# A change to a kernel

A Trainium2 kernel in Tile. Each change is traced through the code before it is run; then its result is given, and at the end why.

## The inputs

From the reference program:

~~~python
D_MODEL = 1024
BATCH = 1
SEQ = 512
DEPTH = 2
CTX_LEN = 256
GRID_W = 64
N_EVEN = (DEPTH + 1) // 2
N_ODD = DEPTH // 2
EPS = 1e-6
RET_HEADS = 4
RET_HEAD_DIM = D_MODEL // 8
RET_W = RET_HEADS * RET_HEAD_DIM
RET_CHUNK = 128
ROPE_BASE = 10000.0
ROPE_PAIRS = (RET_HEAD_DIM // 8, 3 * RET_HEAD_DIM // 16, 3 * RET_HEAD_DIM // 16)
CONV_CH = D_MODEL // 2
CONV_K = 31
EVEN_IN = 4 * RET_W + 2 * CONV_CH
EVEN_MIX = RET_W + CONV_CH
POOL_CH = D_MODEL // 2
POOL_WINDOWS = (2, 4, 8, 16)
POOL_GROUPS = len(POOL_WINDOWS)
POOL_GC = POOL_CH // POOL_GROUPS
SG_CH = D_MODEL // 2
SG_GROUPS = 4
SG_GC = SG_CH // SG_GROUPS
SG_CHUNK = 128
ODD_IN = POOL_CH + 2 * SG_CH
ODD_MIX = POOL_CH + SG_CH
D_FF = ((8 * D_MODEL // 3 + 255) // 256) * 256
kernel_name = 'hybrid_retention_conformer_pool_gmlp_prefix_dit'
_first_inputs = setup_inputs
_narrow_inputs = setup_inputs
~~~

The reference program's inputs, by name, type and shape:

~~~text
x: float32 [1, 512, 1024]
c: float32 [1, 1024]
ctx: float32 [1, 256, 1024]
c_ctx: float32 [1024]
ada_w: float32 [2, 1024, 6144]
ada_b: float32 [2, 6144]
norm_w: float32 [2, 2, 1024]
even_w_in: float32 [1, 1024, 3072]
even_w_out: float32 [1, 1024, 1024]
ret_decay_logit: float32 [1, 2, 4]
conv_dw_w: float32 [1, 31, 512]
conv_ln_w: float32 [1, 512]
conv_ln_b: float32 [1, 512]
odd_w_in: float32 [1, 1024, 1536]
odd_w_out: float32 [1, 1024, 1024]
pool_w: float32 [1, 4, 128, 128]
pool_scale: float32 [1, 512]
sg_ln_w: float32 [1, 512]
sg_ln_b: float32 [1, 512]
sg_w: float32 [1, 4, 128, 128]
sg_b: float32 [1, 4, 128]
ffn_w_gate: float32 [2, 1024, 2816]
ffn_w_up: float32 [2, 1024, 2816]
ffn_w_down: float32 [2, 2816, 1024]
final_norm_w: float32 [1024]
~~~

## The kernel

This version passes the check below. Parts that the changes do not touch are left out, as marked.

~~~python
from contextlib import ExitStack
import numpy as np
import concourse.bass as bass
import concourse.tile as tile
from concourse import mybir
from concourse._compat import with_exitstack
F32 = mybir.dt.float32
F32R = mybir.dt.float32r
BF16 = mybir.dt.bfloat16
AF = mybir.ActivationFunctionType
ALU = mybir.AluOpType
P = 128
D = 1024
KD = 8
T = 512
C = 256
NH = 4
CONV_K = 31
DFF = 2816
EPS = 1e-6
WINDOWS = (2, 4, 8, 16)
GRID_W = 64
# ... lines 23 to 29 stand in the diff
Q_AT = (5, 6, 6, 7)
Q_REST = (0.1, 0.1, 0.2, 0.2)
G_AT = (12.0, 17.0, 22.0, 27.0)
CTX_AT = (30.0, 34.0) + tuple(43.0 + 1.8 * i for i in range(8))
# ... lines 34 to 40 stand in the diff
AR_BUFS = 3
ADA_AHEAD = 6
PUT_DMA = range(4, 8)
WAYS = ((19, None), (20, "slots"), (21, "slots"), (22, "f"), (23, None))
R0_AT = 4.0
PREP_D = ((0, 1), (0, 4), (1, 4))
N0 = 5
PREP = 0.6
ADA_AT = 3
BANKS_G = 6
WAY_V = ("slots", "slots", None, None)
WAY_F = ("extra", None, "slots", None)
PREP_V = ((1, 6),)
PREP_F = ((1, 6),)
PREPARED = 3
AT_ONCE = 4
LATE = 2
SIDE = 5
SIDE_FIRST = 1
SIDE_EACH = 2
SIDE_STEP = 3.5
LATE_STEP = 2
COLD = 3.0
# ... lines 64 to 72 stand in the diff
V_CLW = 136
V_CLB = 140
V_PSC = 144
V_CW = 148
V_N = 272
K_ID = 0
K_EDGE = 128
K_LW = 154
K_N = 160
def edge_cols():
    cols = []
    for w in WINDOWS:
        left = w // 2
# ... lines 86 to 125 left out
class Plan:
    INTO = {"PE": 0.29, "DVE": 0.13, "ACT": 0.13, "POOL": 0.2, "DMA": 1.4}
    def __init__(self):
# ... lines 129 to 131 left out
        self.filler = []
        self.lead = 0.3
        self.table = None
        self.before = {}
    def begin(self):
# ... lines 137 to 141 left out
        self.read = {}
        self.begun = set()
# ... lines 144 to 155 left out
    def run(self, eng, us, ins, out):
# ... lines 157 to 168 left out
        self.begun.add(out.name)
        for i in ins:
            self.read[i.name] = end
    def at(self, when, step):
        self.agenda.append((when, step))
        self.agenda.sort(key=lambda e: e[0])
    def poll(self):
        self.inside = True
        while self.agenda and self.agenda[0][0] <= self.now:
            self.agenda.pop(0)[1]()
        while self.filler and self.free["DVE"] <= self.now + self.lead:
            self.filler.pop(0)[1]()
# ... lines 181 to 185 left out
    def until(self, done):
        n = 0
        while not done():
# ... lines 189 to 191 left out
    def spawn(self, steps):
        def step():
            wait = next(steps, None)
# ... lines 195 to 199 left out
    def main(self, start, out):
        if self.on and not self.inside:
            b = self.before.get(out.name) if out is not None else None
            if b in self.begun:
# ... lines 204 to 210 left out
def trunk_kernel(ctx: ExitStack, tc: tile.TileContext, A, out: bass.AP):
    nc = tc.nc
    const = ctx.enter_context(tc.tile_pool(name="const", bufs=1))
    xres = ctx.enter_context(tc.tile_pool(name="xres", bufs=1))
    wraw = ctx.enter_context(tc.tile_pool(name="wraw", bufs=4))
    whl = ctx.enter_context(tc.tile_pool(name="whl", bufs=5))
    act = ctx.enter_context(tc.tile_pool(name="act", bufs=ACT_SLOTS))
# ... lines 218 to 227 left out
    def bank(kind="g"):
        b = banks[kind].pop(0)
        banks[kind].append(b)
        t = psum.tile([P, 512], F32, name=nm("p" + kind), tag=f"p{b}")
        plan.before[t.name], held[b] = held[b], t.name
        return t
    def by_use(bs):
        return sorted(bs, key=lambda b: plan.read.get(held[b], 1e9 if held[b] in plan.begun else 0.0))
# ... lines 236 to 244 left out
        def f(**kw):
            latest[0] = op(**kw).ins
            us = fixed + kw["in0"].free_size() / 945
            dve[0] += us
            plan.run("DVE", us, [v for n, v in kw.items() if hasattr(v, "free_size") and n != "out"], kw["out"])
        return f
    def pooled(op):
        def f(**kw):
            op(**kw)
            us = 0.35 if "in0" in kw and "in1" not in kw else 0.3 + 0.165 * kw["out"].free_size()
            plan.run("POOL", us, [v for n, v in kw.items() if hasattr(v, "free_size") and n != "out"], kw["out"])
# ... lines 256 to 271 left out
        nc.tensor.matmul(ps, L, R, start=start, stop=stop)
# ... lines 273 to 280 left out
    STT = noted(nc.vector.scalar_tensor_tensor, 0.12)
    GTS = pooled(nc.gpsimd.tensor_scalar)
    GTT = pooled(nc.gpsimd.tensor_tensor)
    vec = const.tile([P, V_N], F32, name="vec")
    kst = const.tile([P, K_N], F32, name="kst")
    lgz = const.tile([P, 8], F32, name="lgz")
    nc.scalar.dma_start(out=lgz, in_=A["ret_decay_logit"].partition_broadcast(P))
    ident = kst[:, K_ID:K_ID + P]
    ones = const.tile([P, P], F32, name="ones")
    nc.vector.memset(ones, 1.0)
    mhalf = const.tile([P, 4], F32, name="mhalf")
    nc.vector.memset(mhalf, -0.5)
    eps = const.tile([P, 1], F32, name="eps")
# ... lines 294 to 300 stand in the diff
        nc.sync.dma_start(out=x, in_=A["xT"][k * P:(k + 1) * P, :])
        xT.append(x)
    nc.sync.dma_start(out=kst, in_=A["kst"])
    cbx = const.tile([P, D], F32, name="cbx")
    filler = []
    pace = {"rate": 0.0, "due": 0.0, "place": False, "lead": LEAD}
    def place(piece):
        at = latest[0]
        if pace["place"]:
            with tc.issue_after(at):
                piece()
        else:
            piece()
        latest[0] = at
    agenda = []
    def tick(us):
# ... lines 317 to 319 left out
        while agenda and agenda[0][0] <= pe[0]:
            agenda.pop(0)[1]()
        if pace["rate"] is None:
            dve[0] = max(dve[0], pe[0] - 0.3)
            while filler and dve[0] + filler[0][0] <= pe[0] + pace["lead"]:
                place(filler.pop(0)[1])
        elif filler:
            pace["due"] += us * pace["rate"]
            while filler and pace["due"] >= filler[0][0]:
                cost, piece = filler.pop(0)
                pace["due"] -= cost
                place(piece)
        else:
            pace["due"] = 0.0
    def at(when, *steps):
        agenda.extend(zip(when, steps))
        agenda.sort(key=lambda e: e[0])
    def flush():
        while agenda:
            agenda.pop(0)[1]()
    def drain(keep=0):
        while len(filler) > keep:
            place(filler.pop(0)[1])
    def low_part(lo, src, hi, name):
        def steps():
# ... lines 345 to 355 left out
        if plan.on:
            plan.spawn(steps())
        else:
            list(steps())
    def split_w(raw, cols, name, pool=None):
        hi = (pool or whl).tile([P, 1024], F32R, name=nm("wh"), tag="wh")
        lo = (pool or whl).tile([P, 1024], F32R, name=nm("wl"), tag="wl")
        ACT(out=hi[:, :cols], in_=raw, func=AF.Copy)
        low_part(lo[:, :cols], raw, hi[:, :cols], name)
        return hi, lo
    def load_w(w, k0, kn, c0, cn, name=None):
        per = 1024 // cn
        res = []
        with tc.high_priority(offset=AHEAD):
            for a in range(0, kn, per):
                n = min(kn - a, per)
                raw = wraw.tile([P, 1024], F32, name=nm("raw"), tag="raw")
                r0 = (k0 + a) * P
                nc.sync.dma_start(out=raw[:, :n * cn].rearrange("p (k c) -> p k c", c=cn),
                                  in_=w[r0:r0 + n * P, c0:c0 + cn].rearrange("(k p) c -> p k c", p=P))
                with ExitStack() as behind:
                    for ins in gate:
                        behind.enter_context(tc.issue_after(ins))
                    hi, lo = split_w(raw[:, :n * cn], n * cn, name)
                for k in range(n):
                    s = slice(k * cn, (k + 1) * cn)
# ... lines 382 to 384 left out
    def feeder(order):
        raw = []
        W = {o[3]: [] for o in order}
        todo = list(order)
        def fetch():
            if len(raw) < len(order):
                w, r0, c0 = order[len(raw)][:3]
                r = wraw.tile([P, 1024], F32, name=nm("raw"), tag="raw")
                with tc.high_priority(offset=AHEAD):
                    nc.sync.dma_start(out=r.rearrange("p (k c) -> p k c", c=512),
                                      in_=w[r0:r0 + 2 * P, c0:c0 + 512].rearrange("(k p) c -> p k c", p=P))
                raw.append(r)
        def prepare():
            n = len(order) - len(todo)
            name, way = todo.pop(0)[3:]
            if way == "slots":
                W[name] += [split(raw[n][:, :T], name='f'), split(raw[n][:, T:], name='f')]
            else:
# ... lines 403 to 405 left out
                hi, lo = split_w(raw[n], 1024, way, pool)
# ... lines 407 to 409 left out
    def mm1(ps, L, R, first, last):
        MM(ps, L, R, start=first, stop=last)
# ... lines 412 to 418 left out
    def mm3(ps, L, R, first, last):
        (lh, ll), (rh, rl) = L, R
        MM(ps, lh, rl, start=first, stop=False)
        MM(ps, lh, rh, start=False, stop=False)
        MM(ps, ll, rh, start=False, stop=last)
# ... lines 424 to 426 left out
    def paired(tiles, operands, after=lambda k: None):
        for a in range(0, len(tiles), 2):
            ps = [bank() for _ in range(2)]
# ... lines 430 to 435 left out
    def gemm(w, kn, c0, ntile, rhs, evac, k0=0, name=None):
        cn = ntile * P
        per = 1024 // cn
        ps = [bank() for _ in range(ntile)]
        for ka in range(0, kn, per):
            kb = min(kn, ka + per)
            W = load_w(w, k0 + ka, kb - ka, c0, cn, name)
            for i in range(ntile):
                for k in range(ka, kb):
                    hi, lo = W[k - ka]
                    s = slice(i * P, (i + 1) * P)
                    mm3(ps[i], (hi[:, s], lo[:, s]), rhs[k], k == 0, k == kn - 1)
        for i in range(ntile):
            evac(i, ps[i])
    def gemm_acc(w, k0, kn, rhs, gate, name=None):
        for half in range(2):
            def ev(i, ps):
                d = half * 4 + i
                STT(out=xT[d], in0=ps, scalar=gate[:, d:d + 1], in1=xT[d], op0=ALU.mult, op1=ALU.add)
            gemm(w, kn, half * 512, 4, rhs, ev, k0, name)
    def rstd_diag(ss, mean_scale):
        n = ss.shape[1]
        nt = n // P
        p4 = bank("m")
        for j in range(nt):
            MM(p4[:, j:j + 1], ss[:, j * P:(j + 1) * P], ones[:, 0:1], start=True, stop=True)
        v = sm(4, "v")[:, :nt]
        TS(out=v, in0=p4[:, :nt], scalar1=mean_scale, scalar2=EPS, op0=ALU.mult, op1=ALU.add)
        r = sm(4, "r")
        GTT(out=r[:, :nt], in0=v, in1=mhalf[:, :nt], op=ALU.pow)
        dg = slot()
        for j in range(nt):
# ... lines 468 to 473 left out
    def sumsq(tiles):
        n = tiles[0].shape[1]
        sums = []
        for t in tiles:
            q = slot()[:, :n]
            ACT(out=q, in_=t, func=AF.Square)
            if len(sums) == 2:
                TT(out=q, in0=sums.pop(0), in1=q, op=ALU.add)
# ... lines 482 to 484 left out
    def norm_half(c, sums, scales, h, ready):
# ... lines 486 to 489 left out
        nt = n // P
        for j in range(nt):
            MM(p4[:, j:j + 1], total[:, j * P:(j + 1) * P], ones[:, 0:1], start=True, stop=True)
        yield [p4[:, :nt]]
        v = sm(4, "v")[:, :nt]
        TS(out=v, in0=p4[:, :nt], scalar1=1.0 / D, scalar2=EPS, op0=ALU.mult, op1=ALU.add)
        r = sm(4, "r")
        GTT(out=r[:, :nt], in0=v, in1=mhalf[:, :nt], op=ALU.pow)
        yield [r[:, :nt]]
        a, s = scales()
        dg = slot()[:, :n]
        for j in range(nt):
# ... lines 502 to 506 left out
        def sub():
            k, kw = late.pop(0)
            STT(**kw)
            ready.append(k)
        for k in range(KD):
# ... lines 512 to 514 left out
            STT(out=t, in0=xT[k][:, c], scalar=a[:, k:k + 1], in1=pb, op0=ALU.mult, op1=ALU.mult)
# ... lines 516 to 526 left out
    def residuals(last, finish, prep=(), at_once=AT_ONCE, end=False):
# ... lines 528 to 530 left out
        def residual(d, i, ps, put, sums):
            yield [ps]
            put()
# ... lines 534 to 544 left out
            if switch[0]:
                ACT(out=first, in_=q[:, :4], func=switch.pop())
# ... lines 547 to 553 left out
            if sums:
                TT(out=q, in0=sums.pop(), in1=q, op=ALU.add)
# ... lines 556 to 559 left out
        for i, c in enumerate(HALVES):
            sums = []
            d = 0
            while d < KD:
                m = at_once if i == d == 0 else 1
                for j, (ps, put) in enumerate(last(range(d, d + m), c)):
                    plan.spawn(residual(d + j, i, ps, put, sums))
                    for _ in range(prep.count((i, d + j))):
# ... lines 568 to 571 left out
    def bridge(last, scales, head, prepare, prep, at_once=AT_ONCE):
        h = [(slot(F32R), slot(F32R)) for _ in range(KD)]
        ready = [[], []]
        prepare_next[0] = prepare
        residuals(last, lambda i, sums: norm_half(HALVES[i], sums, scales, h, ready[i]), prep, at_once)
        for i, c in enumerate(HALVES):
# ... lines 578 to 580 left out
    def put_of(d, ps, c, gate):
        return lambda: STT(out=xT[d][:, c], in0=ps, scalar=gate[:, d:d + 1], in1=xT[d][:, c],
                           op0=ALU.mult, op1=ALU.add)
    def last_of(W, rhs, gate):
        def last(ds, c):
            ps = [bank()[:, :256] for _ in ds]
# ... lines 587 to 590 left out
        return last
    def cross(W, rhs, gate, order, scales, head, prep, func, end=lambda: None):
        drain()
        V, fetch, prepare = feeder(order)
        for _ in order:
            fetch()
        for _ in range(PREPARED):
# ... lines 598 to 607 left out
    def gate_half(W, sg):
        def head(c, h):
            ps = [bank() for _ in range(4)]
            late = LATE if c.start else 0
            for k in range(KD):
                yield k
                for i in range(4):
                    for j in range(k + 1) if i == 3 and k == late else (k,) if i < 3 or k > late else ():
                        mm3(ps[i][:, :256], cols_of(W[j], i), (h[j][0][:, c], h[j][1][:, c]), j == 0, j == KD - 1)
            for i in range(4):
                ACT(out=sg[i][:, c], in_=ps[i][:, :256], func=AF.Silu)
        return head
    def scale_vec(scale, l, i):
        a = const.tile([P, KD], F32, name=nm("av"))
        o = V_NORM + (2 * l + i) * 8
        STT(out=a, in0=scale, scalar=1.0, in1=vec[:, o:o + 8], op0=ALU.add, op1=ALU.mult)
# ... lines 624 to 631 stand in the diff
        mods[(l, m)] = md
        def piece(d):
            def f():
                raw = araw[0].tile([P, D], F32, name=nm("ar"), tag="ar", bufs=AR_BUFS)
                r0 = m * D + d * P
                nc.sync.dma_start(out=raw, in_=A["ada_wT"][l, r0:r0 + P, :])
                row_dot(raw, cbx, acc[:, d:d + 1])
                if d == KD - 1:
                    o = V_ADAB + 48 * l + 8 * m
                    TT(out=md, in0=acc, in1=vec[:, o:o + 8], op=ALU.add)
            return f
        return [(1.2, piece(d)) for d in range(KD)]
    def ada_row(pool, which):
        raw = pool.tile([P, D], F32, name=nm("ar"), tag="ar")
        todo = [(l, m, d) for l, m in which for d in range(KD)]
        accs = {}
        for l, m in which:
            accs[(l, m)] = const.tile([P, KD], F32, name=nm("acc"))
            mods[(l, m)] = const.tile([P, KD], F32, name=nm("mod"))
        def load(n):
            if n < len(todo):
                l, m, d = todo[n]
                nc.sync.dma_start(out=raw, in_=A["ada_wT"][l, m * D + d * P:m * D + (d + 1) * P, :])
        def piece(n, l, m, d):
            def f():
                row_dot(raw, cbx, accs[(l, m)][:, d:d + 1])
                load(n + 1)
                if d == KD - 1:
                    o = V_ADAB + 48 * l + 8 * m
                    TT(out=mods[(l, m)], in0=accs[(l, m)], in1=vec[:, o:o + 8], op=ALU.add)
            return f
        return lambda: load(0), [(1.2, piece(n, *t)) for n, t in enumerate(todo)]
    def ada_ahead(which, n_ar):
        accs = {m: const.tile([P, KD, 2], F32, name=nm("acc")) for m in which}
        raws = {}
        todo = [(m, d) for m in which for d in range(KD)]
        for m in which:
            mods[(0, m)] = const.tile([P, KD], F32, name=nm("mod"))
        def load():
            if len(raws) == len(todo):
                return
            m, d = todo[len(raws)]
            w = A["ada_wT"][0, m * D + d * P:m * D + (d + 1) * P, :]
            if len(raws) < n_ar:
                raw = araw[0].tile([P, D], F32, name=nm("ar"), tag="ar", bufs=AR_BUFS)
                nc.sync.dma_start(out=raw, in_=w)
                raws[(m, d)] = raw[:, :T], raw[:, T:]
            else:
                raws[(m, d)] = slot(), slot()
                for i, raw in enumerate(raws[(m, d)]):
                    nc.sync.dma_start(out=raw, in_=w[:, i * T:(i + 1) * T])
        def piece(m, d, i):
            def f():
                row_dot(raws[(m, d)][i], cbx[:, i * T:(i + 1) * T], accs[m][:, d, i:i + 1])
                if i:
                    load()
                if i and d == KD - 1:
                    acc = accs[m]
                    TT(out=mods[(0, m)], in0=acc[:, :, 0], in1=acc[:, :, 1], op=ALU.add)
                    o = V_ADAB + 8 * m
                    TT(out=mods[(0, m)], in0=mods[(0, m)], in1=vec[:, o:o + 8], op=ALU.add)
            return f
# ... lines 694 to 699 stand in the diff
                if k < HOLD:
                    raw = pool.tile([P, D], F32, name=nm("ar"), tag="ar", bufs=START_BUFS)
                else:
                    raw = whl.tile([P, D], F32, name=nm("ar"), tag=("wh", "wl")[m])
                r0 = m * D + k * P
                nc.sync.dma_start(out=raw, in_=A["ada_wT"][0, r0:r0 + P, :])
                raws.append(raw)
            return raws
        crow = []
        for i in range(2):
            cr = pool.tile([P, D], F32, name=nm("ar"), tag="ar", bufs=START_BUFS)
            nc.gpsimd.dma_start(out=cr[0:1, :], in_=A["c2"][i:i + 1, :])
            crow.append(cr)
        raws = []
        wrs = []
        def load_wr(k):
            wr = wraw.tile([P, D], F32, name=nm("raw"), tag="raw")
            nc.sync.dma_start(out=wr, in_=w_in[k * P:(k + 1) * P, 2048:3072])
            wrs.append(wr)
        cacc = const.tile([P, 2, KD], F32, name="cacc")
        acol = const.tile([P, KD], F32, name="acol")
        xacc = const.tile([P, 2, KD], F32, name="xacc")
        adab = vec[:, V_ADAB:V_ADAB + 16].rearrange("p (m d) -> p m d", m=2)
        cbc = pool.tile([P, D], F32, name="cbc")
        hx = []
        def warm(n, rhs):
            ps = bank()
            for _ in range(n):
# ... lines 728 to 734 left out
        def dots(k, m):
            row_dot(raws[k][m], cbx, xacc[:, m, k:k + 1], last=False)
        def cols(k):
            TT(out=xacc[:, :, k:k + 1], in0=xacc[:, :, k:k + 1], in1=adab[:, :, k:k + 1], op=ALU.add)
            STT(out=acol[:, k:k + 1], in0=xacc[:, 1, k:k + 1], scalar=1.0, in1=vec[:, V_NORM + k:V_NORM + k + 1],
# ... lines 740 to 752 left out
        def q_load():
            wr = wraw.tile([P, 1024], F32, name=nm("raw"), tag="raw")
            r0 = 2 * len(q_raw) * P
            nc.sync.dma_start(out=wr.rearrange("p (k c) -> p k c", c=512),
                              in_=w_in[r0:r0 + 2 * P, 0:512].rearrange("(k p) c -> p k c", p=P))
# ... lines 758 to 764 left out
        lg = const.tile([P, 8], F32, name="lg")
# ... lines 766 to 771 left out
        for k in range(KD):
# ... lines 773 to 775 left out
            if len(sums) == 2:
                TT(out=q, in0=sums.pop(0), in1=q, op=ALU.add)
            sums.append(q)
            if k == 0:
# ... lines 780 to 796 left out
                nlg = const.tile([P, 8], F32, name="nlg")
# ... lines 798 to 808 left out
        TS(out=v, in0=p4[:, :4], scalar1=1.0 / D, scalar2=EPS, op0=ALU.mult, op1=ALU.add)
# ... lines 810 to 826 left out
        ps = [bank() for _ in range(8)]
        ps = ps[4:] + ps[:4]
        for k in range(KD):
# ... lines 830 to 833 left out
            else:
                W = [(wh[0], lo_of(wrs[k][:, :T], wh[0]))]
            t = slot()
            if k == 0:
                STT(out=t, in0=xT[k], scalar=acol[:, k:k + 1], in1=pb, op0=ALU.mult, op1=ALU.mult)
# ... lines 839 to 844 left out
            if k:
                W = [(wh[0], lo_of(wrs[k][:, :T], wh[0]))]
# ... lines 847 to 854 left out
            if k == 0:
                tl = slot(F32R)
                STT(out=tl, in0=t, scalar=xacc[:, 0, k:k + 1], in1=th.bitcast(F32), op0=ALU.add, op1=ALU.subtract)
                hx.append((th, tl))
            else:
                hx.append((th, lo_of(t, th)))
            if k == 0:
                dots(1, 0)
            for i in (4, 5, 6, 7, 0, 1, 2, 3):
                hi, lo = W[i // 4]
                s = slice((i % 4) * P, (i % 4 + 1) * P)
                mm3(ps[i], (hi[:, s], lo[:, s]), hx[k], k == 0, k == KD - 1)
# ... lines 867 to 871 left out
            for _ in range(Q_AT.count(k)):
# ... lines 873 to 877 left out
        for _ in range(N0):
            ctx_cols.pop(0)[1]()
# ... lines 880 to 888 left out
        return hx, us, ctx_cols, cacc, lg, nlg, Wq
    def even_mix(dpool, hx, us, ctx_cols, cacc, lg, nlg, Wq):
# ... lines 891 to 896 left out
        order = [(w_in, 2 * b * P, c0, name, name) for c0, name in ((1536, "g"), (512, "k"), (1024, "v")) for b in range(4)]
        order += [(w_out, 2 * (b + o) * P, c0, name, name)
                  for o, name in ((0, "r"), (2, "c")) for c0 in (0, 512) for b in range(2)]
# ... lines 900 to 903 left out
        for _ in range(2):
# ... lines 905 to 916 left out
        def tap(i, n):
            def f():
                j = order_j[n]
                wcol = cwc[:, i * CONV_K + j:i * CONV_K + j + 1]
                o, src = span(j)
                if n == 0:
                    cv[i] = slot()
                    ACT(out=cv[i], in_=us[i], func=AF.Copy, scale=wcol)
                else:
                    STT(out=cv[i][:, o], in0=us[i][:, src], scalar=wcol, in1=cv[i][:, o], op0=ALU.mult, op1=ALU.add)
            return f
        rope_x = [slot() for _ in range(2)]
# ... lines 929 to 947 left out
        filler.extend(ctx_cols)
        taps = [(0.65, tap(i, j)) for j in range(CONV_K) for i in range(1, 4)]
        late = [(0.65, tap(0, j)) for j in range(CONV_K - SIDE)]
        for n, piece in enumerate(late):
            taps.insert(LATE_STEP * n, piece)
        for n, piece in enumerate(ada(0, 2)):
            taps.insert(20 + n * (ADA_AT + 1), piece)
        filler.extend(taps)
# ... lines 956 to 965 left out
        def ctx_diag():
            cdg.append(rstd_diag(css[0], 1.0 / D))
# ... lines 968 to 971 left out
        ac = const.tile([P, KD], F32, name="ac")
        def ctx_mod(k):
            if k == 0:
                STT(out=ac, in0=cacc[:, 1, :], scalar=1.0, in1=vec[:, V_NORM:V_NORM + 8], op0=ALU.add, op1=ALU.mult)
# ... lines 976 to 984 left out
        for i, ps in paired(range(NH), lambda i, k: (cols_of(Wq[k], i), hx[k])):
# ... lines 986 to 991 left out
        ps = [bank() for _ in range(4)]
        prepare()
        for ka in range(0, KD, 2):
            for i in range(4):
                for k in (ka, ka + 1):
                    mm3(ps[i], cols_of(W["g"][k], i), hx[k], k == 0, k == KD - 1)
            after(ka + 1)
        for i in range(4):
            ev_g(i, ps[i])
        lw = const.tile([P, 2, 2, 4], F32, name="lw")
        xb = const.tile([P, 4], F32, name="xb")
# ... lines 1003 to 1012 left out
        for i, ps in paired(range(NH), lambda i, k: (cols_of(W["k"][k], i), hx[k])):
            kx.append(rope(ps, T, rope_x[0], rope_x[1]))
        kc = []
        for j, ps in paired(range(2), lambda j, k: (cols_of(hc[k], j), W["k"][k]), lambda k: k < KD - 1 and after(k)):
# ... lines 1017 to 1028 left out
        for j, ps in paired(range(2), lambda j, k: (cols_of(hc[k], j), W["v"][k])):
            vd = [slot() for _ in range(2)]
# ... lines 1031 to 1048 left out
        def decay(h):
# ... lines 1050 to 1052 left out
            STT(out=t2[:, mid], in0=lin[:, mid], scalar=lg[:, h:h + 1], in1=t2[:, mid], op0=ALU.mult, op1=ALU.min)
# ... lines 1054 to 1072 left out
        done = [0]
        def freed(k):
            done[0] += 1
            if done[0] > KD:
                after(k)
        for j, ps in paired(range(4), lambda j, k: (cols_of(hx[k], j), W["v"][k]), freed):
# ... lines 1079 to 1102 left out
        def conv_norm():
# ... lines 1104 to 1112 left out
            for i in range(4):
                t = slot()
                STT(out=t, in0=pmn, scalar=-1.0 / 512, in1=cv[i], op0=ALU.mult, op1=ALU.add)
# ... lines 1116 to 1126 left out
            pairs = [(slot(F32R), slot(F32R)) for _ in range(4)]
            late = []
            def sub():
                n, i, kw = late.pop(0)
                TT(**kw)
                conv_cat[(n, i)] = pairs[i][0][:, HALVES[n]], kw["out"]
            for n, c in enumerate(HALVES):
# ... lines 1134 to 1181 left out
        def side_taps(n):
            for _ in range(min(n, len(side))):
                j = side.pop(0)
# ... lines 1185 to 1192 left out
        plan.filler = filler
        plan.begin()
        filler.append((0.0, lambda: plan.spawn(conv_norm())))
        load, dots = ada_ahead((3, 4), 3)
        for _ in range(ADA_AHEAD):
            load()
        filler.extend(dots)
# ... lines 1200 to 1221 left out
        def put_dma(d, ps):
            yield [ps]
            if d not in PUT_DMA:
                STT(out=xT[d], in0=ps, scalar=mods[(0, 2)][:, d:d + 1], in1=xT[d], op0=ALU.mult, op1=ALU.add)
# ... lines 1226 to 1233 left out
        ps = [bank() for _ in range(4)]
# ... lines 1235 to 1249 left out
        def last(ds, c):
            n = HALVES.index(c)
            ps = [bank()[:, :256] for _ in ds]
# ... lines 1253 to 1264 left out
        sg4 = [slot() for _ in range(4)]
        h = bridge(last, scales, gate_half(W["f"], sg4), prepare, PREP_D, 1)
        plan.on = False
        return h, sg4
    def v_half(V, c, h):
        tiles = range(c.start // P, c.stop // P)
        ps = [bank() for _ in tiles]
# ... lines 1272 to 1280 left out
        for ps in v_banks:
# ... lines 1282 to 1284 left out
    def odd_layer(dpool, hx):
# ... lines 1286 to 1309 left out
        def ev_p(i, ps):
# ... lines 1311 to 1326 left out
            STT(out=m, in0=cur[:, o:o + T], scalar=1.0 / w, in1=t[:, PAD:PAD + T], op0=ALU.mult, op1=ALU.subtract)
# ... lines 1328 to 1334 left out
        gemm(w_in, KD, 0, 4, hx, ev_p, name='op')
# ... lines 1336 to 1340 left out
        gemm(w_in, KD, 512, 4, hx, ev_u, name='ou')
# ... lines 1342 to 1354 left out
                                 sgw[:, g * P:(g + 1) * P], start=True, stop=True)
            t = slot()
            TT(out=t.rearrange("p (n q) -> p n q", n=4), in0=ps.rearrange("p (n q) -> p n q", n=4),
               in1=bcr[2][:, g * P:(g + 1) * P].unsqueeze(1).broadcast_to([P, 4, P]), op=ALU.add)
            TT(out=t, in0=t, in1=u[g], op=ALU.mult)
            sg_cat.append(split(t))
        gemm_acc(A["odd_w_out"], 0, 4, pool_cat, mods[(1, 2)], 'oa')
        drain()
        a = scale_vec(mods[(1, 4)], 1, 1)
        sg = [slot() for _ in range(4)]
        order = [(A["ffn_w_gate"][1], 2 * b * P, 0, "f", WAY_F[b]) for b in range(4)]
        W = [load_w(A["odd_w_out"], 4, 4, c0, 512, 'ol') for c0 in (0, 512)]
        h = cross(W, sg_cat, mods[(1, 2)], order, lambda: (a, mods[(1, 3)]),
# ... lines 1368 to 1374 stand in the diff
            self.preps, self.made, self.summed = [], [], 0
            self.by_dma = set()
            self.q = {}
        def load(self, key, w, r0, rows, c0, cn):
            self.loads.append((key, w, r0, rows, c0, cn))
            self.last.append(None)
            return len(self.loads) - 1
        def fetch(self):
            while len(self.raws) < len(self.loads):
                n = len(self.raws)
                if n >= self.RAWS and self.last[n - self.RAWS] >= len(self.made):
                    return
                key, w, r0, rows, c0, cn = self.loads[n]
                own = n % self.RAWS >= 4
                raw = (self.pool if own else wraw).tile([P, 1024], F32, name=nm("raw"), tag="rawx" if own else "raw",
                                                        **({"bufs": self.RAWS - 4} if own else {}))
                nc.sync.dma_start(out=raw[:, :rows * cn].rearrange("p (k c) -> p k c", c=cn),
                                  in_=w[r0 * P:(r0 + rows) * P, c0:c0 + cn].rearrange("(k p) c -> p k c", p=P))
                self.raws.append(raw)
                self.q[key] = [raw[:, :rows * cn]]
        def prep(self, key, uses, sums=None):
            n = len(self.preps)
            for u in uses:
                self.last[u] = n
            self.preps.append((key, sums))
# ... lines 1400 to 1406 left out
        def ahead(self, n):
            while len(self.made) < min(n, len(self.preps)):
# ... lines 1409 to 1413 left out
                parts = [(x, slice(i * w, (i + 1) * w)) for i, x in enumerate(src)]
# ... lines 1415 to 1424 left out
    def combine(a, b, op, out=None):
        out = out or [slot() for _ in range(2)]
# ... lines 1427 to 1433 left out
    def blocks(h, pool):
        n1, n2 = HALVES
        n = n1.stop
        B = {"11": [tuple(x[:, n1] for x in h[k]) for k in range(4)],
# ... lines 1438 to 1441 left out
            def f():
                t = F[name] = pool.tile([P, 4 * n], F32, name=nm("gp"), tag="gp")
                for k in range(4):
                    hi, lo = h[4 * j + k]
                    TT(out=t[:, k * n:(k + 1) * n], in0=hi[:, c].bitcast(F32), in1=lo[:, c].bitcast(F32), op=ALU.add)
            return f
        def sub(out, a, b):
            def f():
                o, x, y = ([F[t]] for t in (out, a, b))
                combine(x, y, ALU.subtract, o)
            return f
        def both(name, f):
            def g():
                B[name] = []
                for c in (slice(0, T), slice(T, 2 * T)):
                    hi, lo = split(F[f][:, c])
                    B[name] += [(hi[:, :n], lo[:, :n]), (hi[:, n:], lo[:, n:])]
            return g
        return B, [quarter("11", 0, n1), quarter("12", 0, n2), sub("11", "12", "11"), quarter("22", 1, n2),
                   sub("12", "22", "12"), sub("22", "22", "11"), both("t2", "22"), both("t1", "11"),
                   quarter("21", 1, n1), sub("21", "21", "22"), both("t3", "12"), both("t4", "21")]
    class Gate:
        def __init__(self, pool, nt, later):
            self.np, self.later = nt // 2, later
            self.t = [pool.tile([P, 1024], F32, name=nm("gp"), tag="gp") for _ in range(2)]
# ... lines 1467 to 1470 left out
        def put(self, i, j, ps, sb=None):
            o = self.at(i, j)
            if sb is None:
                ACT(out=o, in_=self.view(ps), func=AF.Silu)
            else:
                TT(out=o, in0=self.view(ps), in1=self.view(sb), op=ALU.add)
                self.later.append(lambda: ACT(out=o, in_=o, func=AF.Silu))
    class Up:
        def __init__(self, gate):
            self.g = gate
        def put(self, i, j, ps, sb=None):
            o = self.g.at(i, j)
            if sb is not None:
                t = slot()[:, :sb.free_size()]
                TT(out=t, in0=ps, in1=sb, op=ALU.add)
                ps = t
            TT(out=o, in0=self.g.view(ps), in1=o, op=ALU.mult)
    def ffn(l, begun, end, pool, spare, by_dma):
        gate_of_h = list(gate)
        wg, wu, wd = A["ffn_w_gate"][l], A["ffn_w_up"][l], A["ffn_w_down"][l]
        h, sg0 = begun
        g5 = mods[(l, 5)]
        line = Line(pool)
        steps = []
        later, filler = [], []
        start_spare, spare = spare
        n = HALVES[0].stop
        def straight(w, r0, kn, c0, rhs, done, nt=4):
# ... lines 1499 to 1523 stand in the diff
            q = line.q
            load = {}
            for x, r0, cc in (("11", 0, c0), ("21", 0, c0 + hw), ("22", 4, c0 + hw), ("12", 4, c0)):
                load[x] = line.load(key(x), w, r0, 4, cc, hw)
            def s2():
                q[key("s1")] = combine(q[key("21")], q[key("22")], ALU.add)
                q[key("s2")] = combine(q[key("s1")], q[key("11")], ALU.subtract)
            def s3():
                q[key("s3")] = combine(q[key("11")], q[key("21")], ALU.subtract, q[key("21")])
            def s4():
                q[key("s4")] = combine(q[key("12")], q[key("s2")], ALU.subtract, q[key("12")])
            acc, tmp = {}, {}
            def product(to, a, b, fresh, after, uses=(), sums=None):
                m = line.prep(key(a), [load[x] for x in uses], sums)
                def f():
                    hi, lo = line.made[m]
                    if fresh:
                        acc[to] = bank()
                    for p in range(nt // 2):
                        for k in range(4):
                            s = slice(k * hw + p * P, k * hw + (p + 1) * P)
                            o = acc[to][:, p * n:(p + 1) * n]
                            rh, rl = B[b][k]
                            for j, (x, y) in enumerate(((hi, rl), (hi, rh), (lo, rh))):
                                nc.tensor.matmul(o, x[:, s], y, start=fresh and p == k == j == 0, stop=False,
                                                 skip_group_check=True)
                steps.append((f, lambda: after(acc[to][:, cols])))
            def first(ps):
                tmp["out"] = make()
                tmp["u"] = slot()[:, cols]
                ACT(out=tmp["u"], in_=ps, func=AF.Copy)
            def second(ps):
                TT(out=tmp["u"], in0=ps, in1=tmp["u"], op=ALU.add)
            def third(ps):
# ... lines 1558 to 1569 stand in the diff
                    if gate().np == 1:
                        hi, lo = slot(F32R), slot(F32R)
                    else:
                        hi, lo = (pool.tile([P, 1024], F32R, name=nm("gp"), tag="gp") for _ in range(2))
                    for m in range(gate().np):
                        s = slice(m * T, (m + 1) * T)
                        ACT(out=hi[:, s], in_=gate().t[t][:, s], func=AF.Copy)
                        TT(out=lo[:, s], in0=gate().t[t][:, s], in1=hi[:, s].bitcast(F32), op=ALU.subtract)
                        G.append((hi[:, s], lo[:, s]))
                return f
            return [half(0), half(1)]
        B, made_of_h = blocks(h, pool)
        def up(c0, sg, nt):
            G = []
            def ev_up(i, ps):
                t = sg[i]
                TT(out=t, in0=ps, in1=t, op=ALU.mult)
                G.append((slot(F32R), slot(F32R)))
                ACT(out=G[i][0], in_=t, func=AF.Copy)
                for j in range(max(0, i - 1), i + 1 if i == nt - 1 else i):
                    TT(out=G[j][1], in0=sg[j], in1=G[j][0].bitcast(F32), op=ALU.subtract)
            straight(wu, 0, KD, c0, lambda: h, ev_up, nt)
            return G
        def ev_gate(i, ps):
            sg1.append(slot())
            ACT(out=sg1[i], in_=ps, func=AF.Silu)
        sg1 = []
        line.by_dma.update(range(by_dma))
# ... lines 1598 to 1619 stand in the diff
        for c0 in (0, T):
            for k in range(0, 4, 2):
                key = ("last", c0, k)
                W.append(line.prep(key, [line.load(key, wd, done[0] + k, 2, c0, T)]))
        with tc.manual_schedule(engines=by_hand):
            with tc.high_priority(offset=AHEAD), ExitStack() as behind:
                for ins in gate_of_h:
                    behind.enter_context(tc.issue_after(ins))
                line.fetch()
                line.ahead(DEPTH)
            start_spare()
            m = 0
            for f, after in steps:
                if f is None:
                    after()
                    continue
                if spare and (m < KD or m % SPARE == 0):
                    spare.pop(0)[1]()
                f()
                m += 1
                line.sums(m + DEPTH)
                todo, later[:] = later[:], []
                if after:
                    after()
# ... lines 1644 to 1652 stand in the diff
        Wt = [line.made[i] for i in W]
        cut = [[(hi[:, s], lo[:, s]) for hi, lo in Wt[2 * c:2 * c + 2] for s in (slice(0, T), slice(T, 2 * T))] for c in range(2)]
        return end(cut, done[2], g5)
    by_hand |= {mybir.EngineType.DVE, mybir.EngineType.Activation, mybir.EngineType.PE}
    with ExitStack() as even:
        with tc.manual_schedule(engines=by_hand):
            with tc.tile_pool(name="start", bufs=1) as pool:
                begun = even_start(pool)
            banks.update(g=[0, 1, 2, 3], m=[4, 5, 6, 7])
            begun = even_mix(even.enter_context(tc.tile_pool(name="even", bufs=1)), *begun)
    banks.update(g=list(range(BANKS_G)), m=list(range(BANKS_G, 8)))
    def to_odd(W, rhs, gate):
        a = scale_vec(mods[(1, 1)], 1, 0)
        order = [(A["odd_w_in"], 2 * b * P, 1024, "v", WAY_V[b]) for b in range(4)]
        return cross(W, rhs, gate, order, lambda: (a, mods[(1, 0)]), v_half, PREP_V, AF.Gelu, v_end)
# ... lines 1668 to 1675 stand in the diff
        begun = odd_layer(pool, hx)
    def tail(W, rhs, gate):
        n = HALVES[0].stop
        def finish(i, sums):
            c = HALVES[i]
            p4 = [bank("m"), bank()]
            for m, q in enumerate(sums):
                yield [q]
                for j in range(2):
                    MM(p4[j][:, :1], q[:, j * P:(j + 1) * P], ones[:, 0:1], start=m == 0, stop=m == len(sums) - 1)
            yield [p[:, :1] for p in p4]
            v = sm(4, "v")[:, :2]
            for j in range(2):
                TS(out=v[:, j:j + 1], in0=p4[j][:, :1], scalar1=1.0 / D, scalar2=EPS, op0=ALU.mult, op1=ALU.add)
# ... lines 1690 to 1698 left out
            for k in range(0, KD, 2):
                o = slot()
                for d in range(2):
                    STT(out=o[:, n * d:n * (d + 1)], in0=xT[k + d][:, c],
# ... lines 1703 to 1715 left out
    with tc.tile_pool(name="gp", bufs=GP_BUFS) as pool:
        ffn(1, begun, tail, pool, ada_row(ar, [(1, 5)]), 0)
def kernel(**inputs):
# ... lines 1719 to 1750 left out
    A = {n: nc.dram_tensor(f"in_{n}", a.shape, F32, kind="ExternalInput").ap() for n, a in arrays.items()}
    out = nc.dram_tensor("outT", (D, T), F32, kind="ExternalOutput").ap()
# ... lines 1753 to 1756 left out
~~~

## The check

Each version is built for the chip and then run in the instruction-level simulator with its race detector on. The run must end, and the outputs must be finite and agree with the reference within bounds. A version can fail by a data race, a semaphore race, a deadlock, NaN or inf, wrong values, a read of memory that it has not written, or a refusal by the build. The simulator fills memory that was never written with NaN and refuses most reads of bytes that still belong to an earlier tile. Tile gives a tile its slot at its first write; tiles of one tag take their slots in the order in which the code first writes them, while other ready work may be reordered; a deadlock over slots is found when the kernel is built.

## Change 1, to the kernel above

~~~diff
--- before.py
+++ after.py
@@ -23,7 +23,7 @@
 HALVES = (slice(0, 256), slice(256, 512))
 PAIRS = (16, 24, 24)
 AHEAD = 100
-ADA_RATE = 0.12
+ADA_RATE = 0.2
 START_BUFS = 6
 DL = ('q', 'k', 'v', 'r', 'c', 'f')
 LEAD = 2.0
@@ -34,7 +34,7 @@
 CSS_AT = 26.0
 LW_AT = 42.0
 DX_AT = (80.0, 84.0, 88.0, 92.0)
-ACT_SLOTS = 46
+ACT_SLOTS = 45
 WARM0 = 1
 WARM2 = 2
 HOLD = 3
@@ -64,9 +64,8 @@
 SEVENS = (4, 4, 4, 4)
 GP_BUFS = 6
 DEPTH = 5
-SPARE = 2
+SPARE = 3
 BY_DMA = 8
-FILLS = (0, 1, 1, 0, 1, 1, 1, 1, 2, 2, 2)
 V_ADAB = 0
 V_NORM = 96
 V_FIN = 128
@@ -294,7 +293,6 @@
     nc.vector.memset(eps, EPS)
     first = const.tile([P, 4], F32, name="first")
     ACT(out=first, in_=mhalf, func=AF.Exp)
-    dump = const.tile([P, D], BF16, name="dump")
     xT = []
     for k in range(KD):
         x = xres.tile([P, T], F32, name=f"x{k}")
@@ -624,8 +622,9 @@
         return a
     mods = {}
     araw = [None]
+    dump = [None]
     def row_dot(raw, row, dst, last=True):
-        STT(out=raw if last else dump, in0=raw, scalar=1.0, in1=row, op0=ALU.mult, op1=ALU.mult, accum_out=dst)
+        STT(out=raw if last else dump[0], in0=raw, scalar=1.0, in1=row, op0=ALU.mult, op1=ALU.mult, accum_out=dst)
     def ada(l, m):
         acc = const.tile([P, KD], F32, name=nm("acc"))
         md = const.tile([P, KD], F32, name=nm("mod"))
@@ -694,6 +693,7 @@
         return load, [(0.65, piece(m, d, i)) for m, d in todo for i in range(2)]
     def even_start(pool):
         w_in = A["even_w_in"]
+        dump[0] = pool.tile([P, D], BF16, name="dump")
         def load_ada(k):
             raws = []
             for m in range(2):
@@ -1368,7 +1368,7 @@
                   lambda V, c, h: gate_half(V["f"], sg)(c, h), PREP_F, AF.Silu)
         return h, sg
     class Line:
-        RAWS = 5
+        RAWS = 6
         def __init__(self, pool):
             self.pool = pool
             self.loads, self.last, self.raws = [], [], []
@@ -1499,25 +1499,27 @@
             ps = []
             per, cn = 8 // nt, nt * P
             for ka in range(0, kn, per):
+                kb = min(kn, ka + per)
                 key = (w.name, w.offset, r0 + ka, c0)
-                i = line.load(key, w, r0 + ka, per, c0, cn)
+                i = line.load(key, w, r0 + ka, kb - ka, c0, cn)
                 m = line.prep(key, [i])
-                def f(ka=ka, m=m):
+                def f(ka=ka, kb=kb, m=m):
                     if not ps:
                         ps.extend(bank() for _ in range(nt))
                     hi, lo = line.made[m]
                     for i in range(nt):
-                        for k in range(ka, ka + per):
+                        for k in range(ka, kb):
                             s = slice((k - ka) * cn + i * P, (k - ka) * cn + (i + 1) * P)
                             mm3(ps[i], (hi[:, s], lo[:, s]), rhs()[k], k == 0, k == kn - 1)
-                steps.append((f, (lambda: [done(i, p) for i, p in enumerate(ps)]) if ka + per == kn else None))
+                steps.append((f, (lambda: [done(i, p) for i, p in enumerate(ps)]) if kb == kn else None))
         def down(f0, nt, G):
-            for half in range(2):
-                def put(i, ps, half=half):
-                    d = half * 4 + i
+            def piece(d0):
+                def put(i, ps):
+                    d = d0 + i
                     STT(out=xT[d], in0=ps, scalar=g5[:, d:d + 1], in1=xT[d], op0=ALU.mult, op1=ALU.add)
-                straight(wd, f0, nt, half * T, lambda: G, put)
-        def seven(w, c0, nt, B, make):
+                return lambda: straight(wd, f0, nt, d0 * P, lambda: G, put, 2)
+            return [piece(d0) for d0 in range(0, KD, 2)]
+        def seven(w, c0, nt, B, make, between=lambda: None):
             hw = nt // 2 * P
             cols = slice(0, nt // 2 * n)
             key = lambda x: (w.name, w.offset, c0, x)
@@ -1558,12 +1560,19 @@
                 tmp["x"] = slot()[:, cols]
                 TT(out=tmp["x"], in0=ps, in1=tmp["u"], op=ALU.add)
             product("a", "11", "11", True, first, ["11"])
+            between()
             product("b", "s2", "t2", True, second, ["11", "22"], s2)
+            between()
             product("c", "s1", "t1", True, third)
+            between()
             product("d", "s3", "t3", True, lambda ps: tmp["out"].put(1, 1, ps, tmp["x"]), ["21", "11"], s3)
+            between()
             product("a", "12", "21", False, lambda ps: tmp["out"].put(0, 0, ps), ["12"])
+            between()
             product("c", "s4", "22", False, lambda ps: tmp["out"].put(0, 1, ps, tmp["u"]), ["12"], s4)
+            between()
             product("d", "22", "t4", False, lambda ps: tmp["out"].put(1, 0, ps, tmp["u"]), ["22"])
+            between()
         def rows_of(gate, G):
             def half(t):
                 def f():
@@ -1598,22 +1607,24 @@
         filler.extend(made_of_h)
         G = up(0, sg0, 4)
         straight(wg, 0, KD, 4 * P, lambda: h, ev_gate, 2)
-        down(0, 4, G)
+        for f in down(0, 4, G):
+            f()
         f0, done = 6, (4, 2, up(4 * P, sg1, 2))
         for nt in SEVENS:
             gt = []
+            todo = down(*done)
+            count = [0]
+            def between(todo=todo, count=count):
+                count[0] += 1
+                if count[0] % 3 == 0 and todo:
+                    todo.pop(0)()
             def new(gt=gt, nt=nt):
                 gt.append(Gate(pool, nt, later))
                 return gt[0]
-            seven(wg, f0 * P, nt, B, new)
-            if done and f0 + nt < DFF // P:
-                down(*done)
-                done = None
-            seven(wu, f0 * P, nt, B, lambda gt=gt: Up(gt[0]))
+            seven(wg, f0 * P, nt, B, new, between)
+            seven(wu, f0 * P, nt, B, lambda gt=gt: Up(gt[0]), between)
             G = []
             steps.append((None, lambda gt=gt, G=G: filler.extend(rows_of(lambda: gt[0], G))))
-            if done:
-                down(*done)
             done = f0, nt, G
             f0 += nt
         W = []
@@ -1644,9 +1655,8 @@
                 line.ahead(m + DEPTH)
                 for g in todo:
                     g()
-                for _ in range(FILLS[m] if m < len(FILLS) else 1):
-                    if filler:
-                        filler.pop(0)()
+                if filler:
+                    filler.pop(0)()
             for g in later + filler + [f for _, f in spare]:
                 g()
         banks.update(g=list(range(BANKS_G)), m=list(range(BANKS_G, 8)))
@@ -1668,8 +1678,8 @@
     ar = ctx.enter_context(tc.tile_pool(name="ada", bufs=1))
     banks.update(g=list(range(8)), m=list(range(BANKS_G, 8)))
     with tc.tile_pool(name="gp", bufs=GP_BUFS) as pool:
-        hx = ffn(0, begun, to_odd, pool, ada_row(ar, [(0, 5)] + [(1, m) for m in range(4)]), BY_DMA)
-    start, filler[:] = ada_row(ar, [(1, 4)])
+        hx = ffn(0, begun, to_odd, pool, ada_row(ar, [(0, 5)] + [(1, m) for m in range(3)]), BY_DMA)
+    start, filler[:] = ada_row(ar, [(1, 3), (1, 4)])
     pace.update(rate=ADA_RATE, due=0.0, place=True)
     start()
     with tc.tile_pool(name="odd", bufs=1) as pool, tc.tile_pool(name="one", bufs=1) as extra[0]:
~~~

### Trace

1. The hunks in order.
- `ADA_RATE` 0.12 to 0.2: pace of `filler` pieces in the odd layer.
- `ACT_SLOTS` 46 to 45: slots of pool `act`.
- `SPARE` 2 to 3, `FILLS` removed: pace of `spare` and `filler` in `ffn`.
- `dump` [128, 1024] bf16 moves from `const` to the `start` pool, held in `dump[0]`.
- `RAWS` 5 to 6: tag `rawx` in the `gp` pool goes from 1 to 2 slots.
- `straight`: last chunk clipped by `kb`.
- `down`: four pieces of 2 output tiles each, returned as closures.
- `seven`: `between()` after each product.
- SEVENS loop: down pieces interleaved with products; PSUM banks of kind "g".
- Filler loop: one filler per step.
- `ada_row`: (1,3) moves from the first `ffn` to the odd layer.

2. `dump`. It is used only as `out=` of `row_dot` when `last` is false. The printed caller is `dots` inside `even_start`, after `dump[0] = pool.tile(...)`. `ada`, `ada_row` and `ada_ahead` use the default `last=True`. No line reads it. The `ctx_cols` pieces outlive the pool, and their lines are left out.

3. Space during `ffn`, per partition: `act` loses 2048 bytes, `const` loses 2048, `rawx` gains 4096. The net is 0 bytes. In the `start` phase `dump` only moves and `act` shrinks by 2048.

4. `fetch` with `RAWS = 6`. Loads with `n % 6` in 0..3 take tag `raw` (4 slots), and 4..5 take `rawx` with `bufs` 2. `self.last[n - self.RAWS] >= len(self.made)` holds load n back until the last prep of load n-6 is traced.

5. `straight` in `down`. With 2 output tiles, `per = 4`, `cn = 256`. For `down(0, 4, G)`: one chunk, `kb = 4`, 1024 columns, k = 0..3, `start` at k = 0, `put` when `kb == kn`. For `done = (4, 2, ...)`: `kb = 2`, 2 row blocks, 512 columns, slices up to 256 + 256 = 512. How `ahead` splits a 512-wide source is left out. `d0` = 0, 2, 4, 6 with i = 0, 1 covers `xT[0..7]`, and columns `d0 * P` to `d0 * P + 256` of `wd` match.

6. Are all four pieces spent? `count` runs 1..14 over two sevens, and fires at 3, 6, 9, 12: four pops. Trips have f0 = 6, 10, 14, 18 and consume `done` of rows 4, 6, 10, 14. Rows 18..21 go to the `"last"` preps, which ends at 22 = 2816/128.

7. Is `G` complete when a piece reads `rhs()[k]`? The `None` step queues `half(0)` and `half(1)`. One filler runs after each step, so both have run after the second product of the next seven. The first piece follows the third product. For trip 1, `G` comes from `ev_up`, two entries, filled earlier.

8. `B` without `FILLS`. Steps before the first seven: `up(0, sg0, 4)` gives 4 (m 0..3), the gate `straight` with per 4 gives 2, `down` gives 4, `up(..., 2)` gives 2. That is 12 steps, and `made_of_h` has 12 pieces. With one pop per step, the last, `both("t4", "21")`, is traced after step 12. The first product is step 13 and `t4` is read by the seventh. All keys exist before use.

9. PSUM banks. `banks.update(g=list(range(8)), ...)` precedes the first `ffn`, so `bank()` rotates over 8 tags. The `bufs` of the `psum` pool are left out; eight tags of one 2 KiB bank each fill the 8 banks per partition that the Trainium skill page "PSUM — Partial Sum Buffer" states, so each tag has one slot. Allocations in one trip, offset from its first bank:
- gate: a 0, b 1, c 2, piece 1 takes 3, 4, d 5, then product a (5th), product c (6th), piece 2 takes 6, 7, product d (7th).
- up: a 8, b 9, piece 3 takes 10, 11, c 12, d 13, product a (5th), piece 4 takes 14, 15, products c and d.

10. Does a reused tag still have a pending user? Offset 8 reuses 0: gate a finished at its 5th product. Offsets 9, 10, 11 reuse 1, 2, 3: b was read by `second`, c finished at the 6th product, piece 1 was read by `put`. Offset 12 reuses 4, finished. Offset 13 reuses 5: gate d finished at the 7th product, before the up seven. Offsets 14, 15 reuse 6, 7, finished. Next trip: 16 reuses up a (8), finished at its 5th; 20 and 21 reuse up c and d, both finished at the end of the trip. Each trip takes 16 banks, so the pattern repeats. With 8 banks no open accumulator is overtaken.

11. The second `ffn`. The end of `ffn` sets `g=list(range(BANKS_G))`, 6 banks, and no printed update to 8 stands before `ffn(1, ...)`; lines 1703 to 1715 are left out. With 6 banks: gate a holds 0 until the 5th product, and offset 6 is first taken by piece 2, after the 6th. Offset 7 reuses 1. Offset 8 reuses gate c (2), finished. Offset 11 reuses gate d (5), finished. Offsets 12, 13 reuse piece 2. Offset 14 reuses up a (8), whose 5th product and `put` are traced just before piece 4. Offset 15 reuses b. Offsets 16, 17 reuse piece 3; 18, 19 reuse up c, d, finished. Six banks also suffice.

12. Written-bits. Products use `start=fresh and p == k == j == 0`; each accumulator owns its bank, so the `start` of a piece, in another bank, clears none of its bits.

13. Slots under `manual_schedule`. `Gate.t` of the previous trip become `hi`, `lo` from tag `gp`: `half(0)` and `half(1)` take 4 tiles, live until piece 4. The new `Gate` makes 2 at `first`, which take their slots at their first writes. Old gate `t[0]`, `t[1]` are live until the halves read them. Order of first writes: `hi0`, `lo0` after product 1 (with old t0, t1: 4 live; t0 then frees), `hi1`, `lo1` after product 2 (t1 frees), new `t[1]` first written at `put(1, 1)` after product 4 and new `t[0]` at `put(0, 0)` after product 5. Peak is 4 + 2 = 6 = `GP_BUFS`. The previous `G` is released at piece 4, before the trip ends. The count fits exactly. In trip 1 `G` sits in `act` slots, now live longer, with 45 slots; `slot` and `split` are left out, so that total cannot be formed.

14. `mods[(1, 3)]`. `ada_row(ar, [(1, 3), (1, 4)])` creates it; `drain()` in `odd_layer` runs what is left of the 16 pieces before `scale_vec(mods[(1, 4)], ...)` and before `scales()` reads (1,3).

15. `spare` now has 32 pieces. (0,5) is the first 8, popped for m < 8 before each `f()`. `g5` is first read by `put` after step m = 6, the first piece of `down(0, 4, G)`, since 4 + 2 steps precede it. At m = 6 only 7 pieces have been popped (m = 0..6). `mods[(0, 5)]` is written by the `TT` under `if d == KD - 1`, in the 8th piece, popped at m = 7. Before the change the first half of `down` had per = 2, steps m = 6 and 7, with `put` after m = 7, following the 8th pop. Now `put` for d0 = 0 reads `g5[:, 0:1]` one step before any write to it. Both instructions are on VectorE, traced read first, so the order is fixed. The count assumes lines 1598 to 1606 add no steps and that `start_spare` pops nothing, which `lambda: load(0)` confirms.

16. Weighing. Step 15 is certain on every schedule: the `STT` into `xT[0]` reads `mods[(0, 5)]` before its first write. The `act` slot count is only a possible deadlock. The forecast is a read of unwritten memory, with NaN in `xT[0]`, `xT[1]` as its consequence if the read is let through.

Verdict before the run: it reads memory that it has not written, or goes out of bounds (chance of passing: 5 in 100).

### Result

The version read memory that it had not written, or went out of bounds.

~~~text
RuntimeError: Attempt to read data for sbuf tensor mod556_2910 (id: 479) accessed memory that's uninitialized
~~~

## Trying a fix

Step 15 already found this fault: `mod556_2910` is likely the tile `mods[(0, 5)]`, read as `g5`, whose eighth piece is popped at m = 7 while the first two-tile `down` piece evacuates at m = 6. A repair has to trace that piece before the first `put`; `ffn(1, ...)` shares the loop and is mended too.

~~~diff
--- before.py
+++ after.py
@@ -1645,6 +1645,7 @@
                     after()
                     continue
-                if spare and (m < KD or m % SPARE == 0):
-                    spare.pop(0)[1]()
+                for _ in range(2 if m == KD - 2 else m < KD or m % SPARE == 0):
+                    if spare:
+                        spare.pop(0)[1]()
                 f()
                 m += 1
~~~

At m = 6 the seventh and eighth pieces are both popped before `f()`, so the final `TT` writes all columns of `g5` before the first `put`. The same holds for `mods[(1, 5)]`. No tile or slot is added. The eighth row's load follows the seventh `row_dot` and waits on nothing traced later. The failing version passed the build, so a slot deadlock is unlikely; a later read or wrong value that the first fault hid is the main risk. Chance of passing: 85 in 100.

The patched version passed the check.

The run confirms that tracing the eighth piece before the first `put` removes the read of unwritten memory and hides no second fault that the check finds; the patched version was not run on a chip. The patch cures the fault in both calls of `ffn` and keeps the whole change. It gives up one step of spacing: the seventh and eighth pieces share `raw`, so the second `row_dot` waits for its load.

## Why change 1 failed

A read traced before the first write of a tile has no write to wait for, so it takes whatever the slot holds. Before the change the first half of `down` had `per = 2`, which put the first reader of `g5` behind the eighth pop and so protected the same `STT`. Nothing else tied the two lists together.

A chip would be harmed too: `xT[0]` and `xT[1]` would be gated by leftover SBUF bytes (not run).

The trace in hindsight. Step 15 decided it, and its counts of pops and steps hold. Its caution about added steps was not needed, because the diff prints lines 1598 to 1606.

Step 15 did not extend the count to `ffn(1, ...)`, where `mods[(1, 5)]` is read early in the same way. Steps 2, 3, 5, 9, 11 and 13 rested on left-out lines: the `ctx_cols` pieces, the size of `slot`, `ahead`, the `psum` pool, the bank list and `Gate.at`. The patched version keeps 45 `act` slots, `RAWS = 6`, the moved `dump` and the interleaved pieces, so the possible slot deadlock of steps 13 and 16 does not arise in its build.

To carry over. When a change re-cuts a step list whose loop also pops deferred pieces by step number, count the step at which each deferred result is first written and the step at which its first reader now runs.
